# A change to a kernel

A Trainium2 kernel in Tile. Each change is traced through the code before it is run; then its result is given, and at the end why.

## The inputs

From the reference program:

~~~python
D_MODEL = 1024
BATCH = 1
SEQ = 512
DEPTH = 1
BRANCH_WIDTH = D_MODEL
N_BRANCH = 3
EPS = 1e-6
NEG_INF = -1e30
FORCED = 1e4
LRU_WIDTH = BRANCH_WIDTH
LRU_BLOCKS = 8
LRU_BLOCK = LRU_WIDTH // LRU_BLOCKS
CONV_WIDTH = 4
LRU_C = 8.0
NSA_HEADS = 16
NSA_KV_HEADS = 4
NSA_GROUP = NSA_HEADS // NSA_KV_HEADS
NSA_HEAD_DIM = BRANCH_WIDTH // NSA_HEADS
NSA_WIDTH = NSA_HEADS * NSA_HEAD_DIM
CMP_BLOCK = 32
CMP_STRIDE = 16
CMP_HIDDEN = 256
SLC_BLOCK = 64
SLC_TOP_N = 8
SLC_Q_BLOCK = 64
WINDOW = 256
Q_BLOCK = 128
GLA_HEADS = 4
GLA_KEY_WIDTH = D_MODEL // 2
GLA_VALUE_WIDTH = BRANCH_WIDTH
GLA_DK = GLA_KEY_WIDTH // GLA_HEADS
GLA_DV = GLA_VALUE_WIDTH // GLA_HEADS
GLA_GATE_RANK = 16
GLA_TAU = 16.0
GLA_CHUNK = 32
REL_BUCKETS = 32
REL_MAX_EXACT = 16
REL_MAX_DIST = 128
D_FF = -(-8 * D_MODEL // (3 * 256)) * 256
IN_WIDTH = sum(IN_SIZES)
DEPTH_2 = 2
N_MIXERS = 2
SSD_D_INNER = 2 * D_MODEL
SSD_HEAD_DIM = 64
SSD_N_HEADS = SSD_D_INNER // SSD_HEAD_DIM
SSD_N_GROUPS = 4
def setup_inputs(seed=0):
    out = dict(first_inputs(seed))
    for name, value in second_inputs(seed + 1).items():
        if name != "x":
            out[name + "_2"] = value
    return out
def setup_inputs(seed=0):
    import zlib
    import numpy as np
    out = dict(_drawn_inputs(seed))
    spreads = {}
    factors = {'lru_b_gates': 8.0,
     'ssd_conv_b_2': 8.0,
     'ssd_d_2': 8.0,
     'ssd_norm_w_2': 8.0,
     'moe_b_router_group_2': 8.0,
     'moe_b_router_expert_2': 7.078}
    for name, (base, spread) in spreads.items():
        noise = np.random.default_rng([zlib.crc32(name.encode()), seed]).standard_normal(out[name].shape)
        drawn = base * np.exp(spread * noise) if base else spread * noise
        out[name] = jnp.asarray(drawn.astype(out[name].dtype))
    for name, factor in factors.items():
        out[name] = (out[name] * factor).astype(out[name].dtype)
    return out
~~~

## The kernel

This version passes the check below. Parts that the changes do not touch are left out, as marked.

~~~python
import math
from contextlib import ExitStack
import numpy as np
import concourse.bass as bass
import concourse.tile as tile
from concourse import mybir
F = mybir.dt.float32
R = mybir.dt.float32r
BF = mybir.dt.bfloat16
I32 = mybir.dt.int32
AF = mybir.ActivationFunctionType
OP = mybir.AluOpType
# ... lines 13 to 16 left out
D = 1024
# ... lines 18 to 22 left out
class Fill:
    def __init__(self):
        self.q = []
# ... lines 26 to 37 left out
    for _ in range(n):
        next(gen)
        yield
class Scratch:
    def __init__(self, t):
        self.t, self.at = t, 0
    def tile(self, shape, dtype, **kw):
        n = int(np.prod(shape[1:]))
        v = self.t[:shape[0], self.at:self.at + n]
        self.at += n
        return v if len(shape) == 2 else v.rearrange("p (a b) -> p a b", b=shape[-1])
class Cols:
    def __init__(self):
        self.parts, self.at, self.n = [], {}, 0
# ... lines 52 to 55 left out
        self.at[name] = (self.n, a.shape[1])
# ... lines 57 to 60 left out
def make_consts():
# ... lines 62 to 75 left out
    fr = np.float32(500000.0) ** (-np.arange(0, 16, 2, dtype=np.float32) / np.float32(16))
# ... lines 77 to 94 left out
    for i in range(16):
        for t in range(128):
            if cd[i, t] >= 0:
# ... lines 98 to 105 stand in the diff
        self.cst = ctx.enter_context(tc.tile_pool(name="cst", bufs=1))
        self.ps = self.pool(ctx, "ps", space=PSUM)
        cols, c32 = make_consts()
        self.c_at = cols.at
        self.c = self.cst.tile([128, cols.n], F, name="c128")
        nc.sync.dma_start(self.c, a["c128"])
        self.ident = self.cc("ident")
        self.fine = False
        self.half = self.cst.tile([128, 16], F, name="mhalf")
# ... lines 115 to 125 stand in the diff
        return self.c[:, o:o + n]
    def pool(self, st, name, bufs=1, **kw):
        kw.setdefault("reuse_waits", "tile")
        return st.enter_context(self.tc.tile_pool(name=name, bufs=bufs, **kw))
# ... lines 130 to 139 left out
    def row(self, pool, ap, n, name):
        t = pool.tile([128, n], F, name=name)
        self.nc.sync.dma_start(t, bass.AP(tensor=ap.tensor, offset=ap.offset, ap=[[0, 128], [1, n]]))
        return t
    def split(self, raw, hi, lo):
# ... lines 145 to 156 stand in the diff
            nc.sync.dma_start(t[:, :kn, o:o + n],
                              w[r0:r0 + 128 * kn, c0:c0 + n].rearrange("(k p) f -> p k f", p=128))
            o += n
        self.split(t[:, :kn, :o], hi[:, :kn, :o], lo[:, :kn, :o])
        return hi, lo
    def g_fm(self, segs, x, evac, K=8):
        nc = self.nc
        width = sum(n for _, _, n in segs)
        nt = -(-width // 128)
        ps = [None] * nt
        for kc in range(0, K, 4):
            kn = min(4, K - kc)
            hi, lo = self.piece(segs, kc * 128, kn)
            for j in range(nt):
# ... lines 171 to 173 left out
                for k in range(kn):
                    xh, xl = x(kc + k)
                    for i, (w, v) in enumerate(((hi, xh), (hi, xl), (lo, xh))):
# ... lines 177 to 181 left out
    def g_tm(self, segs, x, evac, K=8, wrow=0, tok=lambda v, t: v[:, 128 * t:128 * t + 128]):
# ... lines 183 to 185 left out
        for kc in range(0, K, 4):
            kn = min(4, K - kc)
            hi, lo = self.piece(segs, wrow + kc * 128, kn)
            for t in range(4):
                if kc == 0:
                    ps[t] = self.mm()
                for k in range(kn):
                    xh, xl = x(kc + k)
                    for i, (w, v) in enumerate(((hi, xh), (lo, xh), (hi, xl))):
# ... lines 195 to 199 left out
    def g_out(self, w, x, evac, wrow=0):
        nc = self.nc
        ws = [self.piece([(w, 512 * h, 512)], wrow, 4) for h in range(2)]
        for t in range(4):
            for h in range(2):
                ps = self.mm()
                for k in range(4):
                    xh, xl = x(k)
                    for i, (v, wv) in enumerate(((xh, ws[h][0]), (xh, ws[h][1]), (xl, ws[h][0]))):
                        nc.tensor.matmul(ps, lhsT=v[:, 128 * t:128 * t + 128], rhs=wv[:, k],
                                         start=(k == 0 and i == 0), stop=(k == 3 and i == 2))
# ... lines 211 to 227 stand in the diff
        hi, lo = self.piece2(segs, 0)
        for j in range(-(-width // 128)):
            m = min(128, width - 128 * j)
            ps = self.mm("lin", "lin")
            for k in range(8):
                xh, xl = x(k)
                for i, (w, v) in enumerate(((hi, xh), (hi, xl), (lo, xh))):
# ... lines 235 to 240 left out
    def g_tm2(self, segs, x, evac, tok=lambda v, t: v[:, 128 * t:128 * t + 128]):
        nc = self.nc
        width = sum(n for _, _, n in segs)
        hi, lo = self.piece2(segs, 0)
        for t in range(4):
            ps = self.mm("lin", "lin")
            for k in range(8):
                xh, xl = x(k)
                for i, (w, v) in enumerate(((hi, xh), (lo, xh), (hi, xl))):
# ... lines 250 to 256 left out
        for _ in self.g_fm(*a, **kw):
            pass
    def lin_tm(self, *a, **kw):
        for _ in self.g_tm(*a, **kw):
# ... lines 261 to 264 left out
        self.nc.vector.tensor_scalar(v, ss, scale, eps, op0=OP.mult, op1=OP.add)
# ... lines 266 to 268 left out
    def softplus(self, pool, out, y, n, name):
        nc = self.nc
        t = lambda s: pool.tile([128, n], F, name=name + s)
        ab, z, d, s, s2, p, m = (t(x) for x in ("a", "z", "d", "s", "q", "p", "m"))
        nc.scalar.activation(ab, y, AF.Abs)
        nc.scalar.activation(z, ab, AF.Exp, scale=-1.0)
# ... lines 275 to 306 left out
class Block1:
# ... lines 308 to 320 left out
    def block1_in(self, st, hT):
        nc, a = self.nc, self.a
        with ExitStack() as s2:
            p = self.pool(s2, "in0", bufs=2)
            x = p.tile([128, 4, D], F, name="x0", bufs=1)
            g = p.tile([128, D], F, name="g0", bufs=1)
# ... lines 327 to 331 left out
            for t in range(4):
                j = p.tile([128, D], F, name="j0")
                ss = p.tile([128, 1], F, name="ss0", bufs=4)
                nc.scalar.activation(j, x[:, t], AF.Square, accum_out=ss)
                r = self.rsqrt(p, ss, 1.0 / D, 1e-6, "r0")
                nc.vector.scalar_tensor_tensor(x[:, t], x[:, t], r, g, op0=OP.mult, op1=OP.mult)
                self.transpose_split(x[:, t], hT[0], hT[1], t)
# ... lines 339 to 345 stand in the diff
        sp = p.tile([128, 8], F, name="lamsp")
        self.softplus(p, sp, y, 8, "lamt")
# ... lines 348 to 350 left out
        nc.vector.tensor_scalar(self.m2sp, sp, -2.0, None, op0=OP.mult)
        nc.vector.tensor_scalar(self.m4sp, sp, -4.0, None, op0=OP.mult)
        nc.vector.tensor_scalar(self.hbg, self.v_bg, 0.5, None, op0=OP.mult)
    def lru(self, hT, yd):
        nc, a = self.nc, self.a
        p, q = self.lp, self.lp2
# ... lines 357 to 362 stand in the diff
            nc.gpsimd.memset(xp[:, :3], 0.0)
            nc.scalar.activation(xp[:, 3:], ps, AF.Copy)
            cw = lambda w: self.v_cw[:, w * 8 + n:w * 8 + n + 1]
            xc = q.tile([128, 512], F, name="xc")
            nc.scalar.activation(xc, ps, AF.Identity, bias=self.v_cb[:, n:n + 1], scale=cw(3))
            for w in (2, 1, 0):
                nc.vector.scalar_tensor_tensor(xc, xp[:, w:w + 512], cw(w), xc, op0=OP.mult, op1=OP.add)
            def gates():
                th = []
# ... lines 372 to 378 stand in the diff
                nc.scalar.activation(t, th[0], AF.Tanh, bias=self.m2sp[:, n:n + 1], scale=self.m2sp[:, n:n + 1])
                e = q.tile([128, 512], F, name="e")
                nc.scalar.activation(e, th[0], AF.Exp, bias=self.m4sp[:, n:n + 1], scale=self.m4sp[:, n:n + 1])
                r0 = q.tile([128, 512], F, name="r0", tag="r0")
                nc.vector.tensor_scalar(r0, e, 0.5, 0.5, op0=OP.mult, op1=OP.add)
                nc.vector.scalar_tensor_tensor(e, t, 1.0, r0, op0=OP.subtract, op1=OP.mult)
                nc.vector.scalar_tensor_tensor(w4[:, j], e, 2.0, r0, op0=OP.add, op1=OP.mult)
                nc.vector.scalar_tensor_tensor(a4[:, j], t, 1.0, w4[:, j], op0=OP.add, op1=OP.mult)
                nc.vector.scalar_tensor_tensor(u4[:, j], th[1], 1.0, xc, op0=OP.add, op1=OP.mult)
                nc.gpsimd.tensor_tensor(u4[:, j], u4[:, j], w4[:, j], op=OP.mult)
            later.append(gates)
# ... lines 390 to 397 left out
        def tail(hf, T):
            t4, w4, a4, u4, g4 = T
            nc.scalar.activation(t4, t4, AF.Sqrt, scale=-0.25)
            for j in range(4):
                u = u4[:, j]
                nc.gpsimd.tensor_tensor(u, u, t4[:, j], op=OP.mult)
                h = q.tile([128, 512], F, name="h", tag="r0")
# ... lines 405 to 428 left out
    def nsa_tables(self, st, q):
        nc, a = self.nc, self.a
        p = self.np0 = self.pool(st, "nsa0", side="right")
        self.kcH = p.tile([128, 4, 32], R, name="kcH")
        self.kcL = p.tile([128, 4, 32], R, name="kcL")
        self.vc = p.tile([32, 4, 128], R, name="vc")
# ... lines 435 to 442 left out
        nc.sync.dma_start(t31, bass.AP(tensor=r31.tensor, offset=r31.offset, ap=[[0, 32], [1, 16]]))
        nc.vector.tensor_tensor(tb, tb, t31, op=OP.subtract)
# ... lines 445 to 454 left out
        nc.gpsimd.memset(self.cb[:, :, 0:15], 0.0)
# ... lines 456 to 463 stand in the diff
        self.nsa_bias(0, lambda h: self.ring[h][:, 256:512])
    def cmp_setup(self, st):
# ... lines 466 to 486 left out
            yield from self.g_fm2([(self.a["w_in"][0], 3072 + 256 * ty, 256)], x, ev)
# ... lines 488 to 494 stand in the diff
            ph = self.mm("ph", "lg")
            for j in range(16):
                nc.tensor.matmul(ph[:, 0:155], lhsT=w1[j // 8][:, j % 8, 128 * m:128 * m + 128],
# ... lines 498 to 542 left out
    def nsa_q(self, g, x):
        Q = self.nQ[g] = self.ngp.tile([128, 4, 512], R, name="Q", bufs=2)
        nc = self.nc
        H, L = (slice(0, 64), slice(64, 128))[::1 - 2 * (g % 2)]
        def ev(j, ps):
            for h in range(2):
                s = ps[64 * h:64 * h + 64]
                hi = Q[H, 2 * j + h]
# ... lines 551 to 588 left out
    def nsa_bias(self, g, dst):
# ... lines 590 to 593 left out
    def nsa_cmp(self, g):
        nc, sp = self.nc, self.nsp
        Q = self.nQ[g]
        H = slice(64 * (g % 2), 64 * (g % 2) + 64)
        pc = self.mm("pc", "lg")
# ... lines 599 to 621 left out
    def nsa_a(self, g, b, ty, out):
        nc, sp = self.nc, self.nsp
        Q, (KH, KL) = self.nQ[g], self.nK[g]
        H = slice(64 * (g % 2), 64 * (g % 2) + 64)
# ... lines 626 to 636 left out
        for h in range(4):
            at = h % per * n
# ... lines 639 to 662 left out
    def nsa_pv(self, O, src, V, first, last, n=128):
        nc, tp = self.nc, self.ntp
        pt = self.tp()
        for h in range(4):
            nc.tensor.transpose(pt[:n, 128 * h:128 * h + 128], src(h), self.ident)
        ph = tp.tile([128, 512], R, name="ph")[:n]
        pl = tp.tile([128, 512], R, name="pl")[:n]
# ... lines 670 to 672 left out
    def nsa_c(self, g, b, ty, A, C, yd):
        nc, sp = self.nc, self.nsp
        S = A
        V = self.nV[g]
        if ty == 0:
            self.nO = self.acc("O")
            order = [(kb, kb) for kb in range(b + 1)]
        elif b == 0:
            order = [(0, 0)]
        else:
            order = [(0, b - 1), (1, b)] + ([(2, b - 2)] if b >= 2 else [])
        O = self.nO
        for i, (pos, kb) in enumerate(order):
            self.nsa_pv(O, lambda h: S[h][:, 128 * pos:128 * pos + 128], V[:, kb, ty], ty == 0 and i == 0, False)
            yield
        if ty == 0:
            return
# ... lines 690 to 696 stand in the diff
                          y.rearrange("p (h q) -> p h q", h=4))
        yield
    def nsa(self, x, yd, fills):
        steps = [(g, b, ty) for g in range(4) for b in range(4) for ty in range(2)]
# ... lines 701 to 707 stand in the diff
        for n, (g, b, ty) in enumerate(steps):
            if n % 8 == 0:
# ... lines 710 to 714 left out
            if n < 31:
                if n % 8 == 1 and g < 3:
                    self.nsa_bias(g + 1, lambda h: bias[:, h])
                if n % 8 == 7:
                    fill.flush()
                    for h in range(4):
                        (nc.scalar.copy if h % 2 else nc.gpsimd.tensor_copy)(self.ring[h][:, 256:512], bias[:, h])
                after = self.nsa_a(*steps[n + 1], nxt)
            hp = lambda: self.tc.high_priority(offset=0)
# ... lines 724 to 766 left out
    def gla_head(self, h, yd):
        nc, p, q = self.nc, self.gp2, self.gp3
        qk, v, og = self.gT[h]
        ss = p.tile([128, 4], F, name="gss")
# ... lines 771 to 774 left out
        nc.scalar.activation(la, pg, AF.Abs, bias=self.v_ba[:, h:h + 1])
        nc.scalar.activation(la, la, AF.Exp, scale=-1.0)
        nc.scalar.activation(la, la, AF.Ln, bias=1.0)
# ... lines 778 to 803 left out
        at = self.mm("at", "lg")
# ... lines 805 to 834 left out
        st = None
# ... lines 836 to 866 left out
    def gla(self, x, yd, proj, extra):
        fill = Fill()
        for h in range(4):
# ... lines 870 to 874 left out
            for _ in self.gla_head(h, yd):
# ... lines 876 to 879 left out
    def merge_gates(self, hT, b, p, th, lin, cols):
        nc = self.nc
        for c in range(1024 // cols):
            def ev(j, ps):
                t = p.tile([128, 512], F, name="mth", bufs=8)
                th.append(t)
# ... lines 886 to 888 left out
    def merge_branch(self, b, yd, acc, p, th, mh):
        nc, a = self.nc, self.a
# ... lines 891 to 897 stand in the diff
            def ev(j, ps):
                o = acc[:, 4 * c + j]
                t = th[4 * c + j]
# ... lines 901 to 905 left out
                if b == 2:
                    hi, lo = mh[0][:, 4 * c + j], mh[1][:, 4 * c + j]
                    nc.scalar.activation(hi, o, AF.Copy, scale=0.5)
                    nc.vector.scalar_tensor_tensor(lo, o, 0.5, hi, op0=OP.mult, op1=OP.subtract)
            self.lin_fm([(a["w_branch"][0, b], 512 * c, 512)], lambda k: (yh[:, k], yl[:, k]), ev)
    def norm_add(self, p, o, ss, g, x, name, t):
        nc = self.nc
# ... lines 913 to 920 stand in the diff
            p = self.pool(s2, "out1", bufs=2)
            o = p.tile([128, 4, D], F, name="o1", bufs=1)
            ss = p.tile([128, 8], F, name="o1ss", bufs=1)
            s2_ = p.tile([128, 4], F, name="h2ss", bufs=1)
            g1 = self.row(p, a["norm_g"][0, 1], D, "g1")
            g2 = self.row(p, a["norm_g"][0, 2], D, "g2")
            xs = a["x"][0].rearrange("(t p) f -> p t f", p=128)
            for t in range(4):
                nc.sync.dma_start(x1[:, t], xs[:, t])
            for h in range(2):
                def ev(t, ps):
                    sl = slice(512 * h, 512 * h + 512)
                    nc.scalar.activation(o[:, t, sl], ps, AF.Copy)
# ... lines 934 to 940 stand in the diff
                        nc.vector.scalar_tensor_tensor(o[:, t], x1[:, t], r, g2, op0=OP.mult, op1=OP.mult)
# ... lines 942 to 944 left out
    def ffn(self, hT, x1):
        nc, a = self.nc, self.a
        w1, w2 = a["w_ffn_in"][0], a["w_ffn_out"][0]
# ... lines 948 to 954 stand in the diff
                H = {}
                for c in range(c0, c1):
                    sg = [None] * 2
                    def ev(j, ps):
# ... lines 959 to 962 left out
                        else:
                            t = sg[j - 2]
                            nc.vector.tensor_tensor(t, t, ps, op=OP.mult)
                            hi = p.tile([128, 512], R, name="hh", bufs=14)
                            lo = p.tile([128, 512], R, name="hl", bufs=14)
                            nc.scalar.activation(hi, t, AF.Copy, scale=0.5)
                            nc.vector.scalar_tensor_tensor(lo, t, 0.5, hi, op0=OP.mult, op1=OP.subtract)
                            H[2 * (c - c0) + j - 2] = (hi, lo)
# ... lines 971 to 977 stand in the diff
                        nc.vector.tensor_tensor(w, ps, w, op=OP.add)
# ... lines 979 to 985 stand in the diff
        tc = self.tc
        yd = [tc.dram_tile([8, 128, 512], F, name=f"yd{i}") for i in range(3)]
        with ExitStack() as s1:
            hp = self.pool(s1, "hT")
            hT = [hp.tile([128, 8, 512], R, name=f"hT{i}") for i in range(2)]
            x = lambda k: (hT[0][:, k], hT[1][:, k])
            self.b1_setup(s1)
            th = []
            with ExitStack() as sb, ExitStack() as sr, ExitStack() as sc:
# ... lines 995 to 1008 left out
                with ExitStack() as s2:
# ... lines 1010 to 1012 left out
                    gh = self.pool(s2, "glah", bufs=1)
# ... lines 1014 to 1027 stand in the diff
                        for _ in self.cmp_hidden(1):
                            fill.step(1)
# ... lines 1030 to 1034 left out
                        self.ntp = self.pool(s3, "nsat", bufs=2)
                        self.nsp = self.pool(s3, "nsas", side="right")
# ... lines 1037 to 1048 left out
                    rest = self.gla(x, yd[2], lambda h: self.gla_project(h, x, gh[h % 2]),
                                    self.merge_gates(hT, 0, tp, th, self.g_fm2, 256))
                    rest.flush()
                sb.close()
                self.banks(s1, mm=4)
                with ExitStack() as s2:
                    mp = self.pool(s2, "mrg1")
                    mh = [mp.tile([128, 8, 512], R, name=f"mh{i}") for i in range(2)]
                    with ExitStack() as s3:
                        p = self.pool(s3, "mrg2", bufs=1)
                        acc = p.tile([128, 8, 512], F, name="macc")
                        for b in range(3):
                            if b:
                                th = []
# ... lines 1063 to 1067 left out
                    x1 = self.xres.tile([128, 4, D], F, name="x1")
# ... lines 1069 to 1072 left out
class Block2:
    ALPHA = 4.0 ** 0.25
    def layer_norm(self, p, x, t, sums, g, b, y, j):
# ... lines 1076 to 1079 left out
        ss = p.tile([128, 1], F, name="lnss", bufs=4)
# ... lines 1081 to 1086 left out
    def ssd(self, x):
        nc, a, tc = self.nc, self.a, self.tc
        w = a["ssd_w_in_2"][0]
        with ExitStack() as st:
# ... lines 1091 to 1113 left out
            def ev_dt(j, ps):
# ... lines 1115 to 1128 left out
                pc = self.tp()
# ... lines 1130 to 1174 left out
            def prep(g, c):
# ... lines 1176 to 1179 left out
                src = csd[8 * g:8 * g + 8, cl]
# ... lines 1181 to 1202 left out
            def main(g, c, pre, state, y):
                xsT, BT, CT, Bt = B[g]
                csB, xs, xr, t = pre
                hs = slice(8 * g, 8 * g + 8)
                cl = slice(128 * c, 128 * c + 128)
# ... lines 1208 to 1223 left out
                for e in range(8):
                    nc.tensor.matmul(yd[:, 64 * e:64 * e + 64], lhsT=csB[:, e], rhs=xr[:, 64 * e:64 * e + 64],
# ... lines 1226 to 1233 stand in the diff
                def ev_z(t, ps):
                    z = q.tile([128, 512], F, name="zt", tag="zt", bufs=1)
# ... lines 1236 to 1238 left out
                    ss = q.tile([128, 1], F, name="yss", bufs=4)
                    nc.scalar.activation(z, y[:, t], AF.Square, accum_out=ss)
                    r = self.rsqrt(q, ss, 1.0 / 512.0, 1e-5, "yr")
                    nc.vector.scalar_tensor_tensor(y[:, t], y[:, t], r, nwr, op0=OP.mult, op1=OP.mult)
                yield from self.g_tm([(w, 512 * g, 512)], xx, ev_z)
            def finish(g, y):
                for t in range(4):
                    c = slice(128 * t, 128 * t + 128)
# ... lines 1247 to 1250 left out
                    nc.scalar.activation(yh[:, :, c], v, AF.Copy)
                    nc.vector.tensor_tensor(yl[:, :, c], v, yh[:, :, c], op=OP.subtract)
# ... lines 1253 to 1290 left out
            rows = q.tile([128, 2, D], F, name="lnrows", tag="xsT")
# ... lines 1292 to 1298 left out
class Attn:
# ... lines 1300 to 1325 left out
    def att(self, x):
        nc, a = self.nc, self.a
        w = a["attn_w_qkv_2"][0]
        with ExitStack() as st:
            self.banks(st, lin=2, lg=2)
            xp = self.pool(st, "xT3")
            xT = [xp.tile([128, 8, 512], R, name=f"xT{i}") for i in range(2)]
# ... lines 1333 to 1337 left out
            p = self.pool(st, "att3")
            cos, sin = self.rope_tables(p, p2)
# ... lines 1340 to 1346 stand in the diff
                self.aT[g] = {}
            fill = Fill()
            fill.add(self.att_qk(0, w, xx, cos, sin), self.att_v(0, w, xx))
            fill.flush()
            for g, nxt in ((0, [self.att_qk(2, w, xx, cos, sin), self.att_v(2, w, xx)]),
# ... lines 1352 to 1355 left out
                for k, (i, h) in enumerate(steps):
# ... lines 1357 to 1368 left out
            for k, (i, h) in enumerate(steps):
                if k == 4:
                    S1 = big("S1", "kT")
                Ss.append(self.att_a(1, i, h, ML[1], None if k < 4 else S1[:, k - 4]))
# ... lines 1373 to 1404 left out
            rows = big("lnrows", "qT", (128, 2, D))
# ... lines 1406 to 1446 left out
        for half in range(2):
# ... lines 1448 to 1451 left out
    def att_a(self, g, i, par, ML, S=None):
# ... lines 1453 to 1456 left out
        k0 = 128 * (i - nk + 1)
# ... lines 1458 to 1532 left out
class Moe:
# ... lines 1534 to 1550 left out
        for n, _ in enumerate(units):
# ... lines 1552 to 1572 left out
    def moe_topk(self, p, ts):
# ... lines 1574 to 1594 left out
        m, ix = [], s4("ix")
# ... lines 1596 to 1606 left out
        g0, g1 = self.gate[0][:, ts], self.gate[1][:, ts]
# ... lines 1608 to 1613 left out
        tt(g1, g0, ex, op=OP.mult)
# ... lines 1615 to 1647 left out
    def moe_spill(self, keep, p):
        nc = self.nc
        tt, ts, stt = nc.vector.tensor_tensor, nc.vector.tensor_scalar, nc.vector.scalar_tensor_tensor
        buf, at = p.tile([128, 1024], F, name="spill", tag="OH"), [0]
# ... lines 1652 to 1660 left out
        st = T(32)
        tt(st, end, nb, op=OP.subtract)
# ... lines 1663 to 1669 left out
        ts(key, key, far, None, op0=OP.subtract)
# ... lines 1671 to 1678 left out
        nc.vector.tensor_reduce(et, cmp, axis=AX.X, op=OP.add)
        ts(et, et, 31.0, None, op0=OP.min)
        self.etab = keep.tile([128, 17], I32, name="etab")
        nc.vector.tensor_copy(self.etab[:, 0:16], et)
        nc.vector.tensor_copy(self.etab[:, 16:17], end[:, 31:32])
    def mload(self, src, t):
# ... lines 1685 to 1720 stand in the diff
        for w in (wg, wu):
            wv = w.rearrange("o (p k) f -> p (o k) f", k=8)
# ... lines 1723 to 1725 left out
    def expert_up(self, piece, XG):
        nc, q = self.nc, self.mq
        sb = []
        for which in range(2):
            ps = self.mm()
            n = 0
            for h in range(2):
                pc = piece()
                for hl in range(2):
                    for k in range(4):
                        nc.tensor.matmul(ps, lhsT=XG(4 * h + k), rhs=pc[hl][:, k], start=(n == 0), stop=(n == 15))
# ... lines 1737 to 1742 left out
            sb.append(s)
        return sb
    def expert_mid(self, sb):
        nc, q = self.nc, self.mq
        pt = self.tp()
        for n, s in enumerate(sb):
# ... lines 1749 to 1751 left out
        th = q.tile([128, 256], F, name="mth")
        nc.scalar.activation(th, pt[:, 0:256], AF.Tanh, scale=0.5)
        nc.vector.scalar_tensor_tensor(th, th, 1.0, pt[:, 0:256], op0=OP.add, op1=OP.mult)
        nc.vector.scalar_tensor_tensor(th, th, 0.5, pt[:, 256:512], op0=OP.mult, op1=OP.mult)
        H = q.tile([128, 4, 2, 64], R, name="H", bufs=2)
        tv = th.rearrange("p (j s) -> p j s", j=4)
        nc.scalar.activation(H[:, :, 0], tv, AF.Copy)
        nc.vector.tensor_tensor(H[:, :, 1], tv, H[:, :, 0], op=OP.subtract)
        return H
    def expert_down(self, piece, H, Y, half, gate):
        nc, q = self.nc, self.mq
        py = [self.mm("py0"), self.mm("py1")]
        for h in range(2):
            pc = piece()
            for k in range(2):
# ... lines 1767 to 1773 stand in the diff
            nc.scalar.activation(ys, py[n][64:128], AF.Copy, scale=gate)
            nc.vector.scalar_tensor_tensor(Y[64 * half:64 * half + 64, 512 * n:512 * n + 512], py[n][0:64], gate, ys,
                                           op0=OP.mult, op1=OP.add)
    def slots_out(self, rows, Y, tok):
        nc, q = self.nc, self.mq
        yy = self.myy.tile([128, 2, D], R, name="yy")
        sel = q.tile([128, 512], R, name="sel", bufs=3)
        nc.vector.tensor_scalar(sel[rows], self.iota[rows], tok[rows], None, op0=OP.is_equal)
        nc.scalar.activation(yy[rows, 0], Y[rows], AF.Copy)
        nc.vector.tensor_tensor(yy[rows, 1], Y[rows], yy[rows, 0], op=OP.subtract)
        return rows, yy, sel
    def combine(self, x, group, alpha=1.0, done=None):
        nc = self.nc
        for t in range(4):
            for h in range(2):
                s = slice(512 * h, 512 * h + 512)
                ps = self.acc("cmb")
                if done is not None:
                    nc.tensor.matmul(ps, lhsT=self.ident, rhs=x[:, t, s], start=True, stop=False)
                n = 0
                for rows, yy, sel in group:
                    for hl in range(2):
                        nc.tensor.matmul(ps, lhsT=sel[rows, 128 * t:128 * t + 128], rhs=yy[rows, hl, s],
                                         start=(n == 0 and done is None), stop=(n == 2 * len(group) - 1))
# ... lines 1798 to 1807 left out
    def moe_overflow(self, i, x, X2, wg, wu, wd):
        nc, tc, q = self.nc, self.tc, self.mq
        n = nc.values_load(self.etab[0:1, 16:17], min_val=0, max_val=15)
        with tc.For_i(0, n) as j:
            e = nc.sync.value_load(self.etab[0:1, bass.ds(j, 1)], min_val=0, max_val=31)
            W = [q.tile([128, 4, 4, 128], R, name="XG", bufs=2) for _ in range(2)]
            eq = [W[0][:, :, 0, 0:64], W[0][:, :, 0, 64:128]]
            OH = W[0][:, :, 1, 0:64]
            for k in range(2):
                nc.vector.tensor_tensor(eq[k], self.cc("sio")[:, None, :].to_broadcast([128, 4, 64]),
                                        self.rk[k][:, :, None].to_broadcast([128, 4, 64]), op=OP.is_equal)
                nc.vector.tensor_scalar(self.rk[k], self.rk[k], 64.0, None, op0=OP.subtract)
            nc.vector.tensor_tensor(OH, eq[0], eq[1], op=OP.add)
            XG = W[1].rearrange("p e k f -> p (e k) f")[:, 0:8]
            for k in range(8):
                ps = self.acc("xg")
                for hl in range(2):
                    for t in range(4):
                        nc.tensor.matmul(ps[:, 64 * hl:64 * hl + 64], lhsT=X2[t][:, hl, k::8], rhs=OH[:, t],
# ... lines 1827 to 1834 left out
            tg = q.tile([128, 2], F, name="otg")
            self.token_gate(tg[0:64, 0:1], tg[0:64, 1:2], ps[0:64, 0:1], ps[0:64, 1:2], ps[0:64, 2:3])
# ... lines 1837 to 1846 stand in the diff
    def token_gate(self, tok, gate, v, gh, gl):
        nc = self.nc
# ... lines 1849 to 1851 left out
    def gather(self, e, X2):
        nc, q = self.nc, self.mq
        OH = q.tile([128, 4, 256], R, name="OH")
# ... lines 1855 to 1859 left out
        for kk in range(2):
            xg = q.tile([128, 4, 4, 128], R, name="XG", bufs=2)
            XG.append(xg)
            for k in range(4):
                ps = self.acc("xg")
                for hl in range(2):
                    for t in range(4):
                        nc.tensor.matmul(ps[:, 256 * hl:256 * hl + 256], lhsT=X2[t][:, hl, 4 * kk + k::8], rhs=OH[:, t],
# ... lines 1868 to 1874 left out
        for pr in range(2):
# ... lines 1876 to 1880 left out
            for u in range(2):
                r = slice(64 * u, 64 * u + 64)
# ... lines 1883 to 1886 left out
        return XG
    def moe(self, x, i, done=None):
# ... lines 1889 to 1896 stand in the diff
            self.msrc, self.mready, self.mcount = [], [], 0
            v = [self.mviews(wg[e:e + 1], wu[e:e + 1], wd[e:e + 1]) for e in range(32)]
            for e in range(33):
                self.msrc += (v[e][:4] if e < 32 else []) + (v[e - 1][4:] if e else [])
# ... lines 1901 to 1913 left out
            with ExitStack() as s1, ExitStack() as sx:
                xp = self.pool(sx, "mx")
                X2 = [xp.tile([128, 2, D], R, name=f"X{t}") for t in range(4)]
# ... lines 1917 to 1919 left out
                nc.gpsimd.tensor_tensor(self.lt16[:, 0], self.cc("le"), self.ident, op=OP.subtract)
                nc.gpsimd.memset(self.lt16[:, 1], 1.0)
                for t in range(4):
                    nc.scalar.activation(X2[t][:, 0], x[:, t], AF.Copy)
                    (nc.gpsimd, nc.vector)[t % 2].tensor_tensor(X2[t][:, 1], x[:, t], X2[t][:, 0], op=OP.subtract)
                self.moe_slots(r, p)
                self.moe_values(r, p)
                self.mzero = p.tile([128, 1], F, name="mzero")
# ... lines 1928 to 1931 left out
                for e in range(33):
# ... lines 1933 to 1943 left out
                    if e < 32:
                        H = self.expert_mid(sb)
# ... lines 1946 to 1955 left out
                    group.append(self.slots_out(slice(0, 128), Y, self.tok[:, c:c + 1]))
# ... lines 1957 to 1960 left out
                rows = self.myy.tile([128, 2, D], F, name="lnrows", tag="yy")
                for n, v in enumerate((a["ln_g_2"][i, 1], a["ln_b_2"][i, 1])):
                    self.bc_row(rows[:, n], v)
                def norm(t):
                    self.layer_norm(q, x, t, self.msum[:, t], rows[:, 0], rows[:, 1],
                                    q.tile([128, D], F, name="lny", tag="OH"), q.tile([128, D], BF, name="lnj", tag="ys"))
                    if done is not None:
# ... lines 1968 to 1973 stand in the diff
        x = self.x
# ... lines 1975 to 1985 left out
def kernel(**inputs):
# ... lines 1987 to 1991 left out
    for name in _INS + ["c128", "c32"]:
        v = cols.array() if name == "c128" else c32 if name == "c32" else np.ascontiguousarray(inputs[name])
        arrays[f"in_{name}_dram"] = v
        aps[name] = nc.dram_tensor(f"in_{name}_dram", v.shape, mybir.dt.from_np(v.dtype), kind="ExternalInput").ap()
    out = nc.dram_tensor("out_0_dram", (1, S, D), F, kind="ExternalOutput").ap()
# ... lines 1997 to 2000 left out
~~~

## The check

Each version is built for the chip and then run in the instruction-level simulator with its race detector on. The run must end, and the outputs must be finite and agree with the reference within bounds. A version can fail by a data race, a semaphore race, a deadlock, NaN or inf, wrong values, a read of memory that it has not written, or a refusal by the build. The simulator fills memory that was never written with NaN and refuses most reads of bytes that still belong to an earlier tile. Tile gives a tile its slot at its first write; tiles of one tag take their slots in the order in which the code first writes them, while other ready work may be reordered; a deadlock over slots is found when the kernel is built. The race detector takes semaphore waits and drains, with what follows from them, as order. Queue order serves between TensorE's matmuls and transposes, except in the row-tile case below; on another engine it does not order a compute instruction's write after an earlier compute instruction's read, whatever the distance. It also counts as data races, when nothing orders them, two engines on one PSUM bank and 32-partition quadrant, reads included; two matmuls from different row tiles of one tiling mode into one bank and quadrant; and two Pool instructions in which different Q7 cores both read or both write the same 16 partitions, the cores being counted from each operand's start partition. A wait on an engine's compute instruction covers its earlier compute instructions. Most reads of SBUF or PSUM bytes last written under another tensor's name are refused, padding included.

## Change 1, to the kernel above

~~~diff
--- before.py
+++ after.py
@@ -98,8 +98,30 @@
                 ohc[b[i, t], i, t] = 1.0
     c32 = np.concatenate([oh, np.broadcast_to(neg, (32, 384)), ohc.reshape(32, -1)], 1)
     return c, np.ascontiguousarray(c32, np.float32)
+class Slot:
+    def __init__(self, base, i):
+        pair = lambda name, n, at: [base.in_slot(f"{k}{name}_{i}", i, [128, n], d, 4 * at) for k, d in (("raw", F), ("lo", R))]
+        self.whole = pair("", 2048, 0)
+        self.cut = {c: (pair(f"a{c}", c, 0), pair(f"b{c}", 2048 - c, c)) for c in (1024, 1536)}
+    def rest(self, nc, hi, n, cut):
+        k, f = hi.shape[1:]
+        parts, k0 = [], 0
+        for e, (raw, lo) in zip((nc.vector, nc.gpsimd), self.cut[cut]):
+            raw, lo = (v.rearrange("p (k f) -> p k f", f=f) for v in (raw, lo))
+            k1 = k0 + lo.shape[1]
+            e.tensor_tensor(lo[:, :, :n], raw[:, :, :n], hi[:, k0:k1, :n], op=OP.subtract)
+            parts += [lo[:, i] for i in range(k1 - k0)]
+            k0 = k1
+        return Rows(parts)
+class Rows:
+    def __init__(self, rows):
+        self.rows = rows
+    def __getitem__(self, ix):
+        p, k, f = ix if len(ix) == 3 else (*ix, slice(None))
+        return self.rows[k][p, f]
 class Base:
-    SLOTS = 5
+    SLOTS = 7
+    CUT = 1536
     def __init__(self, ctx, tc, a, out):
         self.ctx, self.tc, self.nc, self.a, self.out = ctx, tc, tc.nc, a, out
         nc = self.nc
@@ -115,11 +137,10 @@
         nc.gpsimd.memset(self.half, -0.5)
         self.ones512 = self.cst.tile([128, 128], F, name="ones")
         nc.vector.memset(self.ones512, 1.0)
-        at = -(-nc.sbuf_base // 32) * 32
-        nc.alloc_sbuf_tensor("wring", [128, self.SLOTS * 2048], F)
-        self.slots = [[nc.alloc_sbuf_tensor_at(f"{n}{i}", [128, 2048], d, offset=at + 8192 * i).ap()
-                       for n, d in (("wraw", F), ("wlo", R))] for i in range(self.SLOTS)]
-        self.nslot = 0
+        self.slot0 = -(-nc.sbuf_base // 32) * 32
+        nc.alloc_sbuf_tensor("slots", [128, self.SLOTS * 2048], F)
+        self.slots = [Slot(self, i) for i in range(self.SLOTS)]
+        self.order, self.at = range(5), 0
         self.wsp = self.pool(ctx, "wsp", bufs=2)
     def cc(self, name):
         o, n = self.c_at[name]
@@ -145,12 +166,14 @@
         nc = self.nc
         nc.scalar.activation(hi, raw, AF.Copy)
         nc.vector.tensor_tensor(lo, raw, hi, op=OP.subtract)
-    def wslot(self, k):
-        self.nslot += 1
-        return [v.rearrange("p (k f) -> p k f", k=k) for v in self.slots[self.nslot % self.SLOTS]]
+    def in_slot(self, name, i, shape, dtype, at=0):
+        return self.nc.alloc_sbuf_tensor_at(name, shape, dtype, offset=self.slot0 + 8192 * i + at).ap()
+    def wslot(self):
+        self.at += 1
+        return self.slots[self.order[self.at % len(self.order)]]
     def piece(self, segs, r0, kn):
         nc = self.nc
-        t, lo = self.wslot(4)
+        t, lo = (v.rearrange("p (k f) -> p k f", k=4) for v in self.wslot().whole)
         hi = self.wsp.tile([128, 4, 512], R, name="whi")
         o = 0
         for w, c0, n in segs:
@@ -211,17 +234,15 @@
                 evac(t, h, ps)
                 yield
     def piece2(self, segs, r0):
-        t, lo = self.wslot(8)
+        slot = self.wslot()
+        t = slot.whole[0].rearrange("p (k f) -> p k f", k=8)
         hi = self.wsp.tile([128, 8, 256], R, name="whi")
         o = 0
         for w, c0, n in segs:
             self.nc.sync.dma_start(t[:, :, o:o + n], w[r0:r0 + 1024, c0:c0 + n].rearrange("(k p) f -> p k f", p=128))
             o += n
-        nc = self.nc
-        nc.scalar.activation(hi[:, :, :o], t[:, :, :o], AF.Copy)
-        for e, k in ((nc.vector, slice(0, 5)), (nc.gpsimd, slice(5, 8))):
-            e.tensor_tensor(lo[:, k, :o], t[:, k, :o], hi[:, k, :o], op=OP.subtract)
-        return hi, lo
+        self.nc.scalar.activation(hi[:, :, :o], t[:, :, :o], AF.Copy)
+        return hi, slot.rest(self.nc, hi, o, self.CUT)
     def g_fm2(self, segs, x, evac):
         nc = self.nc
         width = sum(n for _, _, n in segs)
@@ -339,7 +360,7 @@
     def lru_setup(self, st):
         nc, a = self.nc, self.a
         p = self.lp = self.pool(st, "lru1")
-        self.lru_w = p.tile([128, 16, 128], F, name="lru_w")
+        self.lru_w = self.in_slot("lru_w", 5, [128, 16, 128], F)
         nc.sync.dma_start(self.lru_w, a["lru_w_gates"][0].rearrange("g n c e -> c (g n) e"))
         y = p.tile([128, 8], F, name="lamn")
         nc.vector.tensor_scalar(y, self.v_lam, -1.0, None, op0=OP.mult)
@@ -357,6 +378,7 @@
         w_in = a["w_in"][0]
         x = lambda k: (hT[0][:, k], hT[1][:, k])
         later = []
+        tanhs = self.in_slot("tanhs", 6, [128, 4, 512], F)
         def conv(n, j, T, ps):
             t4, w4, a4, u4, g4 = T
             xp = q.tile([128, 515], F, name="xp")
@@ -372,7 +394,7 @@
                 for g in range(2):
                     pg = self.mm("pg", "lg")
                     nc.tensor.matmul(pg, lhsT=self.lru_w[:, g * 8 + n], rhs=xc, start=True, stop=True)
-                    h = q.tile([128, 512], F, name=f"th{g}")
+                    h = tanhs[:, 2 * (n % 2) + g]
                     nc.scalar.activation(h, pg, AF.Tanh, bias=self.hbg[:, g * 8 + n:g * 8 + n + 1], scale=0.5)
                     th.append(h)
                 t = t4[:, j]
@@ -456,8 +478,9 @@
         nc.gpsimd.memset(self.cb[:, :, 31:56], BIG)
         nc.vector.tensor_tensor(self.cb[:, :, 15:31], ps[:, :256].rearrange("p (c h) -> p h c", h=16),
                                 self.cc("cmask")[:, None, :].to_broadcast([128, 16, 16]), op=OP.add)
-    def nsa_ring(self, p):
-        self.ring = [p.tile([128, 640], F, name=f"ring{i}") for i in range(4)]
+    def nsa_ring(self):
+        r = self.in_slot("nsa_ring", 5, [128, 4, 640], F)
+        self.ring = [r[:, i] for i in range(4)]
         for r in self.ring:
             self.nc.gpsimd.memset(r[:, 0:256], 0.0)
             self.nc.gpsimd.tensor_copy(r[:, 512:640], self.cc("wmask"))
@@ -488,7 +511,7 @@
     def cmp_hidden(self, ty):
         nc, a, q = self.nc, self.a, self.cq
         hid = q.tile([128, 2, 4, 31], F, name=f"hid{ty}")
-        w1 = [self.wslot(8)[0] for _ in range(2)]
+        w1 = [self.wslot().whole[0].rearrange("p (k f) -> p k f", k=8) for _ in range(2)]
         for jh in range(2):
             nc.sync.dma_start(w1[jh], a["cmp_w1"][0, ty, 1024 * jh:1024 * jh + 1024].rearrange("(j p) f -> p j f", p=128))
         for m in range(2):
@@ -690,7 +713,7 @@
         self.nsa_pv(O, lambda h: C[:, b, h], self.vc[:, g], False, True, 32)
         t = sp.tile([64, 512], F, name="yt")
         nc.scalar.activation(t, O[64:128], AF.Copy)
-        y = sp.tile([64, 512], F, name="yb")
+        y = self.ny
         nc.scalar.activation(y, O[0:64], AF.Copy)
         nc.gpsimd.tensor_tensor(y, y, t, op=OP.add)
         nc.sync.dma_start(yd[2 * g:2 * g + 2, :, 128 * b:128 * b + 128].rearrange("f (e d) q -> d (f e) q", d=64),
@@ -701,7 +724,8 @@
         fill = Fill()
         nxt = []
         nc = self.nc
-        bias = self.ntp.tile([128, 4, 256], F, name="bias", bufs=1)
+        bias = self.in_slot("nsa_bias", 5, [128, 4, 256], F, 10240)
+        self.ny = self.in_slot("nsa_y", 5, [64, 512], F, 14336)
         C = self.nsa_cmp(0)
         for _ in self.nsa_a(*steps[0], nxt):
             pass
@@ -891,7 +915,7 @@
         yh = p.tile([128, 8, 512], R, name="yh")
         yl = p.tile([128, 8, 512], R, name="yl")
         for k in range(2):
-            t = self.wslot(4)[0]
+            t = self.wslot().whole[0].rearrange("p (k f) -> p k f", k=4)
             nc.sync.dma_start(t, yd[4 * k:4 * k + 4].rearrange("k p t -> p k t"))
             self.split(t, yh[:, 4 * k:4 * k + 4], yl[:, 4 * k:4 * k + 4])
         for c in range(2):
@@ -913,8 +937,8 @@
         s = p.tile([128, 1], F, name=name + "s", bufs=4)
         nc.vector.tensor_tensor(s, ss[:, 2 * t:2 * t + 1], ss[:, 2 * t + 1:2 * t + 2], op=OP.add)
         r = self.rsqrt(p, s, 1.0 / D, 1e-6, name)
-        nc.vector.scalar_tensor_tensor(o[:, t], o[:, t], r, g, op0=OP.mult, op1=OP.mult)
-        nc.vector.tensor_tensor(x[:, t], x[:, t], o[:, t], op=OP.add)
+        nc.vector.scalar_tensor_tensor(o, o, r, g, op0=OP.mult, op1=OP.mult)
+        nc.vector.tensor_tensor(x[:, t], x[:, t], o, op=OP.add)
     def block1_out(self, mh, x1, hT):
         nc, a = self.nc, self.a
         with ExitStack() as s2:
@@ -934,7 +958,7 @@
                     j = p.tile([128, 512], F, name="j1")
                     nc.scalar.activation(j, ps, AF.Square, accum_out=ss[:, 2 * t + h:2 * t + h + 1])
                     if h == 1:
-                        self.norm_add(p, o, ss, g1, x1, "n1", t)
+                        self.norm_add(p, o[:, t], ss, g1, x1, "n1", t)
                         jj = p.tile([128, D], F, name="jj")
                         nc.scalar.activation(jj, x1[:, t], AF.Square, accum_out=s2_[:, t:t + 1])
                         r = self.rsqrt(p, s2_[:, t:t + 1], 1.0 / D, 1e-6, "n2")
@@ -948,7 +972,7 @@
         x = lambda k: (hT[0][:, k], hT[1][:, k])
         with ExitStack() as s2:
             p = self.pool(s2, "ffn", bufs=2)
-            o = p.tile([128, 4, D], F, name="o2", bufs=1)
+            o = [v[:, t] for v in (self.in_slot(f"o2_{i}", 5 + i, [128, 2, D], F) for i in range(2)) for t in range(2)]
             ss = p.tile([128, 8], F, name="o2ss", bufs=1)
             g3 = self.row(p, a["norm_g"][0, 3], D, "g3")
             for part, (c0, c1) in enumerate(((0, 6), (6, 11))):
@@ -971,7 +995,7 @@
                     self.lin_fm([(w1, 256 * c, 256), (w1, 2816 + 256 * c, 256)], x, ev)
                 for h in range(2):
                     def ev(t, ps):
-                        w = o[:, t, 512 * h:512 * h + 512]
+                        w = o[t][:, 512 * h:512 * h + 512]
                         if part == 0:
                             nc.scalar.activation(w, ps, AF.Copy)
                             return
@@ -979,7 +1003,7 @@
                         j = p.tile([128, 512], F, name="j2")
                         nc.scalar.activation(j, w, AF.Square, accum_out=ss[:, 2 * t + h:2 * t + h + 1])
                         if h == 1:
-                            self.norm_add(p, o, ss, g3, x1, "n3", t)
+                            self.norm_add(p, o[t], ss, g3, x1, "n3", t)
                     self.lin_tm([(w2, 512 * h, 512)], lambda k: H[k], ev, K=2 * (c1 - c0), wrow=256 * c0)
     def block1(self, st):
         nc = self.nc
@@ -1014,14 +1038,13 @@
                     with ExitStack() as s3:
                         self.ngp = self.pool(s3, "nsag")
                         self.nQ, self.nK, self.nV = {}, {}, {}
-                        rp = self.pool(s3, "nsar")
                         fill = Fill()
                         fill.add(self.nsa_q(0, x))
                         fill.step(2)
                         for _ in self.cmp_hidden(0):
                             fill.step(1)
                         fill.flush()
-                        self.nsa_ring(rp)
+                        self.nsa_ring()
                         fill.add(self.nsa_q(1, x))
                         fill.step(2)
                         self.cmp_out(0)
@@ -1226,8 +1249,7 @@
                                      start=True, stop=True)
                 nc.vector.tensor_tensor(y[:, c], yd, t, op=OP.add)
                 return sn
-            yh = p.tile([128, 4, 512], R, name="yh")
-            yl = p.tile([128, 4, 512], R, name="yl")
+            yh, yl = (self.in_slot(n, 5 + i, [128, 4, 512], R) for i, n in enumerate(("ssd_yh", "ssd_yl")))
             def zgate(g, y):
                 nwr = q.tile([128, 512], F, name="nwr", bufs=1)
                 self.bc_row(nwr, a["ssd_norm_w_2"][0, 512 * g:512 * g + 512])
@@ -1340,7 +1362,7 @@
             self.aT = {}
             xx = lambda k: (xT[0][:, k], xT[1][:, k])
             big = lambda name, tag, shape=(128, 4, 512), dt=F: self.ap1.tile(list(shape), dt, name=name, tag=tag)
-            u = [p.tile([128, 4, 512], F, name="u0"), None, p.tile([128, 4, 512], F, name="u2")]
+            u = [self.in_slot("u0", 5, [128, 4, 512], F), None, self.in_slot("u2", 6, [128, 4, 512], F)]
             ML = [p.tile([128, 4, 2, 8], F, name=f"ml{g}") for g in range(3)]
             steps = [(i, h) for i in range(4) for h in range(2)]
             for g in (0, 2, 1):
@@ -1685,36 +1707,33 @@
         self.nc.sync.dma_start(t.rearrange("p (k f) -> p k f", k=src.shape[1]), src)
     def mprefetch(self, n):
         while self.msrc and len(self.mready) < n:
-            c = self.mcount
+            if 7 <= self.mcount < 9:
+                t = self.myy.tile([128, 2048], F, name="mraw", tag="yy")
+                self.mready.append((t, None))
+            else:
+                slot = self.wslot()
+                t = slot.whole[0]
+                self.mready.append((t, slot))
             self.mcount += 1
-            lo = None
-            if 6 <= c < 9:
-                t = self.myy.tile([128, 2048], F, name="mraw", tag="yy")
-            elif (c if c < 6 else c - 9) % 6 == 5:
-                t = self.mext.tile([128, 2048], F, name="mraw")
-            else:
-                t, lo = (v[:, 0] for v in self.wslot(1))
-            src = self.msrc.pop(0)
-            self.mload(src, t)
-            self.mready.append((t, lo, src.shape[1]))
+            self.mload(self.msrc.pop(0), t)
     def mpiece(self):
         self.mprefetch(1)
         return self.msplit(*self.mready.pop(0))
-    def msplit(self, t, lo, ne):
-        nc = self.nc
-        hi = (self.wsp, self.mhi)[self.nsplit % 3 == 2].tile([128, 2048], R, name="whi")
+    def msplit(self, t, slot):
+        nc = self.nc
+        hi = (self.wsp, self.mhi)[self.nsplit % 3 == 2].tile([128, 4, 512], R, name="whi")
         self.nsplit += 1
-        if lo is None:
-            lo = self.mlo.tile([128, 2048], R, name="mlo")
+        tv = t.rearrange("p (k f) -> p k f", k=4)
         if self.mzero is None:
-            nc.scalar.activation(hi, t, AF.Copy)
+            nc.scalar.activation(hi, tv, AF.Copy)
         else:
-            nc.scalar.activation(hi, t, AF.Identity, bias=self.mzero)
-        c = 1216
-        nc.vector.tensor_tensor(lo[:, :c], t[:, :c], hi[:, :c], op=OP.subtract)
-        nc.gpsimd.tensor_tensor(lo[:, c:], t[:, c:], hi[:, c:], op=OP.subtract)
-        v = lambda z: z.rearrange("p (k f) -> p k f", k=ne)
-        return v(hi), v(lo)
+            nc.scalar.activation(hi, tv, AF.Identity, bias=self.mzero)
+        if slot is not None:
+            return hi, slot.rest(nc, hi, 512, 1024)
+        lo = self.myy.tile([128, 4, 512], R, name="mlo", tag="yy")
+        for e, k in ((nc.vector, slice(0, 2)), (nc.gpsimd, slice(2, 4))):
+            e.tensor_tensor(lo[:, k], tv[:, k], hi[:, k], op=OP.subtract)
+        return hi, lo
     @staticmethod
     def mviews(wg, wu, wd):
         r = []
@@ -1767,7 +1786,7 @@
                 for hl in range(2):
                     for n in range(2):
                         nc.tensor.matmul(py[n], lhsT=H[:, 2 * h + k].rearrange("p h s -> p (h s)"),
-                                         rhs=pc[hl][:, k, 512 * n:512 * n + 512],
+                                         rhs=pc[hl][:, 2 * k + n],
                                          start=(h == 0 and k == 0 and hl == 0), stop=(h == 1 and k == 1 and hl == 1))
         for n in range(2):
             ys = q.tile([128, 512], F, name="ys")[0:64]
@@ -1837,10 +1856,9 @@
             Y = q.tile([128, D], F, name="oY", tag="OH")
             src = self.mviews(wg[bass.ds(e, 1)], wu[bass.ds(e, 1)], wd[bass.ds(e, 1)])
             def piece():
-                s = src.pop(0)
-                t, lo = (v[:, 0] for v in self.wslot(1))
-                self.mload(s, t)
-                return self.msplit(t, lo, s.shape[1])
+                slot = self.wslot()
+                self.mload(src.pop(0), slot.whole[0])
+                return self.msplit(slot.whole[0], slot)
             self.expert_down(piece, self.expert_mid(self.expert_up(piece, lambda k: XG[:, k])), Y, 0, tg[0:64, 1:2])
             for _ in self.combine(x, [self.slots_out(slice(0, 64), Y, tg[:, 0:1])]):
                 pass
@@ -1889,8 +1907,7 @@
         nc, a, tc = self.nc, self.a, self.tc
         wg, wu, wd = a["moe_w_gate_2"][i], a["moe_w_up_2"][i], a["moe_w_down_2"][i]
         with ExitStack() as st:
-            self.mext = self.pool(st, "mext")
-            self.mlo = self.pool(st, "mlo")
+            self.order = range(self.SLOTS)
             self.mhi = self.pool(st, "mhi")
             self.myy = self.pool(st, "myy", bufs=3)
             self.nsplit = 0
@@ -1968,6 +1985,7 @@
                         done(t)
                 for _ in self.combine(x, last, 1.0, norm):
                     pass
+            self.order = range(5)
 class Kernel(Base, Block1, Block2, Attn, Moe):
     def run(self):
         self.block1(self.ctx)
~~~

### Trace

1. Hunks in order.
- `Slot`/`Rows`: per slot, names `raw_i`/`lo_i` (2048 fp32) and cut pairs `rawa{c}`, `loa{c}`, `rawb{c}`, `lob{c}` for c = 1024, 1536, all over the same bytes. `rest` subtracts per part. SLOTS goes from 5 to 7.
- `__init__`, `in_slot`, `wslot`: the ring is 57344 bytes per partition, `order = range(5)`, counter `at`.
- `piece`: the whole pair, rearranged with k=4.
- `piece2`: DMA into `whole[0]`, `lo` comes from `slot.rest(..., self.CUT)`.
- `lru_w` moves to slot 5, `tanhs` to slot 6.
- `nsa_ring` at slot 5, offset 0. `nsa_bias` at offset 10240, `nsa_y` at 14336.
- `cmp_hidden`, `merge_branch`: `whole[0]`.
- `norm_add` takes a 2-D `o`. The ffn `o` moves to slots 5 and 6.
- Pool `nsar` removed.
- `ssd_yh`, `ssd_yl`, `u0`, `u2` move to slots 5 and 6.
- `mprefetch`/`msplit`: pieces 7 and 8 come from tag `yy`, the rest from slots. `mlo` moves to tag `yy`. `hi` is [128,4,512].
- `expert_down` index `2*k+n`. The overflow `piece`.
- `moe`: `mext` and `mlo` pools removed, `order` is 7 wide, then back to 5.
The diff changes no semaphore and no PSUM tag.

2. Layout. Slot i starts at `slot0 + 8192*i`. For c=1536, `a` covers bytes 0 to 6143 and `b` starts at `4*1536` = 6144 with 512 elements, ending at 8192. For c=1024 the split falls at 4096. `nsa_ring` is 4·640·4 = 10240 bytes, `nsa_bias` is 4096 bytes (10240 to 14336), and `nsa_y` is 2048 bytes (14336 to 16384). The three end exactly at the end of slot 6 without overlap. `lru_w`, `tanhs`, `o2_i`, `ssd_yh`, `ssd_yl`, `u0` and `u2` are 8192 bytes each. The ring grows by 16 KiB while pool tiles of about that size leave each phase. The total cannot be formed from the printed lines.

3. Shapes in `rest` for `piece2`. `hi` is [128,8,256], so f=256. Part `a` has 1536/256 = 6 rows (k 0 to 5, VectorE), and part `b` has 2 rows (k 6 and 7, GpSimd). `Rows` holds 8 rows. `lo[:, k, cols]` gives `rows[k][:, cols]` and `lo[:, k]` gives the full row. For the MoE, f=512 and cut 1024 give 2+2 rows. All operands are SBUF and start at partition 0, so the GpSimd subtract is legal and each Q7 core stays on its own 16 partitions. The arithmetic is that of the old `lo = raw - hi`.

4. Who writes the bytes that `rest` reads? In `piece2`: `t = slot.whole[0]`, then `dma_start(t[:, :, o:o + n], ...)`. The writer's name is `raw_i`. ScalarE reads `t` under `raw_i`, which matches. Then `e.tensor_tensor(lo[:, :, :n], raw[:, :, :n], hi[...])` runs with `raw` taken from `self.cut[cut]`, and that tensor is `rawa1536_i` for VectorE and `rawb1536_i` for GpSimd. Does any instruction write under those names? `self.cut` is used only in `rest`, where `raw` is an input alone. The DMAs in `piece2`, `mload`, `cmp_hidden` and `merge_branch` all target `whole[0]`. The bytes read as `rawa1536_i` were therefore last written as `raw_i`. The check states that most reads of bytes last written under another tensor's name are refused.

5. Test against the earlier aliasing. The old code read `t` under `wraw{i}`, the DMA's own name, and wrote `wlo{i}`. The matmuls then read `wlo{i}`, the subtract's name. Every read matched its writer, and only writes crossed names. The new `piece` keeps this, with `raw_i` read and `lo_i` written and then read. In `rest` the outputs `loa`/`lob` are written and read by the matmuls under one name. The single read that crosses names is `raw[:, :, :n]` in `rest`, so the old pattern does not cover it.

6. When is it met? `g_fm2` and `g_tm2` call `piece2`, for example `self.g_fm2([(self.a["w_in"][0], 3072 + 256 * ty, 256)], x, ev)` and `merge_gates(..., self.g_fm2, 256)`, both inside block 1. The call order in lines 995 to 1008 is left out. At the first such call, for slot s, the DMA writes `raw_s` and ScalarE writes `hi`. The VectorE subtract waits on `hi`, whose copy waited on the DMA, so the data has landed and the read is ordered. It fails on the name alone, on every schedule.

7. Ordering across names. The subtract overwrites bytes that ScalarE read as `raw_s`, and it reads `hi`, the output of that copy, so the write comes after the read. The next DMA into `raw_s`, five `wslot` calls later, must follow the matmuls that read `loa`/`lob`. No printed line orders these two names. The tracking of hand-placed aliases is the builder's. That access comes after the read in step 4.

8. Slots 5 and 6 in block 1. `lru_w` is written by DMA and read by matmul under one name. `tanhs[:, 2*(n%2)+g]` uses rows 0,1 for n=0, rows 2,3 for n=1, rows 0,1 for n=4 and rows 2,3 for n=7. `gates` writes and reads both rows inside one call, before the call for n+2 is traced. `nsa_ring` memsets over `lru_w` and the first 2048 bytes of `tanhs`, which is sound only once the LRU has finished. The lines that place `lru` against `nsa` are left out. Ring columns 0:256 and 512:640 are written in `nsa_ring`, and 256:512 by `nsa_bias(0, ...)`. `ny` is written by ScalarE, added on GpSimd, and read by the DMA. The next step's ScalarE write must follow that DMA, a dependency within one name.

9. ffn. The list gives `o[0]`, `o[1]` from `o2_0` and `o[2]`, `o[3]` from `o2_1`. Part 0 writes both halves h with `AF.Copy` before part 1 adds. `norm_add` receives [128,1024] from both callers. `ssd_yh`/`ssd_yl` are written in `finish`. The writers of `u0` and `u2` are left out.

10. MoE. `mload` views the slot with `k=src.shape[1]`. A down piece [2,1024] read as [4,512] puts (k,n) at row `2*k+n`: (0,0)→0, (0,1)→1, (1,0)→2, (1,1)→3. The index is right for `hi` and for `Rows`. `slot.rest(nc, hi, 512, 1024)` reads `rawa1024_s` after a DMA into `raw_s`, the same crossing as in step 4. On tag `yy` with bufs=3, piece 7 and piece 8 hold two slots, and the `mlo` of 7 takes the third. The `mlo` of 8 takes the slot of raw 7, which is released by its subtracts. No cycle shows. The prefetch depth is left out. With 7 ring slots, pieces 0 to 6 use distinct slots.

11. Weighing. The read of `rawa1536_s`/`rawb1536_s` after a DMA under `raw_s` follows from printed lines, happens on every schedule, and comes at the first `piece2` call in block 1. Below it rank the possible race of a ring DMA against matmuls reading the cut names and the handover from `lru_w`/`tanhs` to the NSA tensors, both resting on omitted lines or on builder tracking. A refusal for space would come earlier but cannot be shown. The forecast is a refused read of bytes last written under another tensor's name.

Verdict before the run: it reads memory that it has not written, or goes out of bounds (chance of passing: 30 in 100).

### Result

The version read memory that it had not written, or went out of bounds.

~~~text
RuntimeError: Attempt to read data for sbuf tensor rawb1536_1_85 (id: 28) accessed memory that's potentially conflicting with
  - raw_1_77 (line 170, 
~~~

## Trying a fix

Step 4 found it. `rawb1536_1_85` (id 28) is `rest`'s GpSimd input in slot 1; `raw_1_77` is the DMA's name; line 170 is the `in_slot` allocation, where the text is cut. `rest` must read through `whole[0]`, which also cures the MoE's cut 1024.

~~~diff
--- before.py
+++ after.py
@@ -101,14 +101,15 @@
 class Slot:
     def __init__(self, base, i):
-        pair = lambda name, n, at: [base.in_slot(f"{k}{name}_{i}", i, [128, n], d, 4 * at) for k, d in (("raw", F), ("lo", R))]
-        self.whole = pair("", 2048, 0)
-        self.cut = {c: (pair(f"a{c}", c, 0), pair(f"b{c}", 2048 - c, c)) for c in (1024, 1536)}
+        low = lambda name, n, at: base.in_slot(f"lo{name}_{i}", i, [128, n], R, 4 * at)
+        self.whole = [base.in_slot(f"raw_{i}", i, [128, 2048], F), low("", 2048, 0)]
+        self.cut = {c: (low(f"a{c}", c, 0), low(f"b{c}", 2048 - c, c)) for c in (1024, 1536)}
     def rest(self, nc, hi, n, cut):
         k, f = hi.shape[1:]
         parts, k0 = [], 0
-        for e, (raw, lo) in zip((nc.vector, nc.gpsimd), self.cut[cut]):
-            raw, lo = (v.rearrange("p (k f) -> p k f", f=f) for v in (raw, lo))
+        raw = self.whole[0].rearrange("p (k f) -> p k f", f=f)
+        for e, lo in zip((nc.vector, nc.gpsimd), self.cut[cut]):
+            lo = lo.rearrange("p (k f) -> p k f", f=f)
             k1 = k0 + lo.shape[1]
-            e.tensor_tensor(lo[:, :, :n], raw[:, :, :n], hi[:, k0:k1, :n], op=OP.subtract)
+            e.tensor_tensor(lo[:, :, :n], raw[:, k0:k1, :n], hi[:, k0:k1, :n], op=OP.subtract)
             parts += [lo[:, i] for i in range(k1 - k0)]
             k0 = k1
~~~

Rows `k0:k1` of `whole[0]` are the same bytes as before, read under the name that the DMA wrote. VectorE writes only rows 0 to 5 (cut 1536) or 0 and 1 (cut 1024), so GpSimd's rows still belong to `raw_i`. The old `wraw`/`wlo` pair passed with that pattern. No space is added. The handovers in slots 5 and 6 and the `yy` tiles remain untested and could hide a second fault. Chance of passing: 76 in 100.

The patched version passed the check.

The run confirms the cause: the read, now through `whole[0]`, is accepted and no second fault shows. Addresses, arithmetic and split between VectorE and GpSimd stay as they were: the patch mends the naming and changes nothing that is computed. It gives up the `rawa`/`rawb` names, which had no writer. The MoE's cut 1024 goes through the same lines. The patched version was not run on a chip.

## Why change 1 failed

The rule comes from the check's statement: most reads of bytes last written under another tensor's name are refused. The original kernel also aliased its slots, but its subtract read `wraw`, the DMA's own name.

For this read only the checker objects: the addresses hold the loaded weights, and the subtract depends on `hi`, whose copy follows the DMA. No chip run shows this.

The trace in hindsight. The forecast was right. Step 4 decided it; step 5 ruled out the old aliasing as cover.

Step 4, "all target `whole[0]`", is false for `mload`: pieces 7 and 8 go to `mraw` tiles of tag `yy`. Step 8, "memsets over `lru_w` and the first 2048 bytes of `tanhs`", is false: the memsets cover 4 × 1024 bytes, 512 of them in `tanhs`; 2048 is the tensor's overlap. Step 2, "leave each phase", claims too much: in the diff `block1_out` keeps its pool tile `o1`, and `merge_branch` gives up none.

Step 6 followed the VectorE read; the message names the GpSimd one. Step 7 left the order across names open. Steps 2, 6, 8, 9 and 10 rested partly on left-out lines.

The build accepted the space. The patched version keeps DMAs over `lo` names and the slot 5 and 6 handovers, and passed with the race detector on.

To carry over. When a change adds hand-placed tensors over the same SBUF bytes, find for each read the instruction that last wrote those bytes, and see that it wrote them under the name that the read uses. Of reads under a name used as input alone, over bytes written under another name, most are refused by the simulator even when the read is ordered and the bytes are right.
